# A change to a kernel

A Trainium2 kernel in raw Bass. Each change is traced through the code before it is run; then its result is given, and at the end why.

## The inputs

From the reference program:

~~~python
D_MODEL = 1024
BATCH = 1
SEQ = 256
DEPTH = 1
DEC_BATCH = 8
DEC_SEQ = 8
PAST_LEN = 1024
PAGE_SIZE = 128
GLA_HEADS = 4
GLA_DK = D_MODEL // 2 // GLA_HEADS
GLA_DV = D_MODEL // GLA_HEADS
GLA_LOWRANK = 16
GLA_GATE_NORM = 16.0
GLA_CHUNK = 16
MOBA_HEADS = 8
MOBA_HD = 64
MOBA_BLOCK = 256
MOBA_TOPK = 3
MOBA_QCHUNK = 16
ROPE_THETA = 10000.0
N_EXPERTS = 32
TOP_K = 4
D_FF = D_MODEL
SWIGLU_LIMIT = 7.0
SWIGLU_ALPHA = 1.702
MOE_BLOCK = 128
EPS = 1e-6
GLA_KW = GLA_HEADS * GLA_DK
GLA_VW = GLA_HEADS * GLA_DV
MOBA_W = MOBA_HEADS * MOBA_HD
IN_SPLITS = (GLA_KW, GLA_KW, GLA_VW, GLA_VW, GLA_LOWRANK, MOBA_W, MOBA_W, MOBA_W, D_MODEL, D_MODEL)
IN_WIDTH = 2 * GLA_KW + 2 * GLA_VW + GLA_LOWRANK + 3 * MOBA_W + 2 * D_MODEL
kernel_name = 'hybrid_gla_moba_moe_decode_step'
_drawn_inputs = setup_inputs
def setup_inputs(seed: int = 0) -> dict:
    key = jax.random.key(seed)
    ks = jax.random.split(key, 32)
    n_pages = PAST_LEN // PAGE_SIZE
    n_used = DEC_BATCH * n_pages
    n_pool = n_used + (n_used + 3) // 4
    def nrm(k, shape, scale):
        return jax.random.normal(k, shape, jnp.float32) * scale
    D = D_MODEL
    return {
        'x_prompt': nrm(ks[0], (BATCH, SEQ, D), 1.0),
        'x_sample': nrm(ks[1], (DEC_BATCH, DEC_SEQ, D), 1.0),
        'cache_k': nrm(ks[2], (DEPTH, n_pool, PAGE_SIZE, MOBA_HEADS, MOBA_HD), 1.0),
        'cache_v': nrm(ks[3], (DEPTH, n_pool, PAGE_SIZE, MOBA_HEADS, MOBA_HD), 1.0),
        'state_gla': nrm(ks[4], (DEPTH, DEC_BATCH, GLA_HEADS, GLA_DK, GLA_DV), 1.0),
        'page_table': jax.random.permutation(ks[5], n_pool)[:n_used].reshape(DEC_BATCH, n_pages).astype(jnp.int32),
        'c_prompt': nrm(ks[6], (BATCH, D), 1.0),
        'c_sample': nrm(ks[7], (DEC_BATCH, D), 1.0),
        'w_ada': nrm(ks[8], (DEPTH, D, 6 * D), D ** -0.5),
        'b_ada': nrm(ks[9], (DEPTH, 6 * D), 0.01),
        'g_norm1': 1.0 + nrm(ks[10], (DEPTH, D), 0.02),
        'w_in': nrm(ks[11], (DEPTH, D, IN_WIDTH), D ** -0.5),
        'w_gla_a2': nrm(ks[12], (DEPTH, GLA_LOWRANK, GLA_KW), GLA_LOWRANK ** -0.5),
        'b_gla_a2': nrm(ks[13], (DEPTH, GLA_KW), 0.1),
        'g_gla_head': 1.0 + nrm(ks[14], (DEPTH, GLA_DV), 0.02),
        'w_proj_gla': nrm(ks[15], (DEPTH, GLA_VW, D), GLA_VW ** -0.5),
        'w_proj_moba': nrm(ks[16], (DEPTH, MOBA_W, D), MOBA_W ** -0.5),
        'w_out': nrm(ks[17], (DEPTH, D, D), D ** -0.5),
        'g_norm2': 1.0 + nrm(ks[18], (DEPTH, D), 0.02),
        'w_router': nrm(ks[19], (DEPTH, D, N_EXPERTS), D ** -0.5),
        'b_router': nrm(ks[20], (DEPTH, N_EXPERTS), 0.01),
        'w_gate_up': nrm(ks[21], (DEPTH, N_EXPERTS, D, 2 * D_FF), D ** -0.5),
        'b_gate_up': nrm(ks[22], (DEPTH, N_EXPERTS, 2 * D_FF), 0.01),
        'w_down': nrm(ks[23], (DEPTH, N_EXPERTS, D_FF, D), D_FF ** -0.5),
        'b_down': nrm(ks[24], (DEPTH, N_EXPERTS, D), 0.01),
        'g_final': 1.0 + nrm(ks[25], (D,), 0.02),
    }
def setup_inputs(seed=0):
    import zlib
    import numpy as np
    out = dict(_drawn_inputs(seed))
    spreads = {}
    factors = {'g_norm1': 2.721,
     'g_gla_head': 3.607,
     'b_gate_up': 38.225,
     'b_down': 55.177,
     'g_final': 7.639,
     'g_norm2': 3.526,
     'b_router': 6.247}
    for name, (base, spread) in spreads.items():
        noise = np.random.default_rng([zlib.crc32(name.encode()), seed]).standard_normal(out[name].shape)
        drawn = base * np.exp(spread * noise) if base else spread * noise
        out[name] = __import__('jax').numpy.asarray(drawn.astype(out[name].dtype))
    for name, factor in factors.items():
        out[name] = (out[name] * factor).astype(out[name].dtype)
    return out
~~~

## The kernel

This version passes the check below. Parts that the changes do not touch are left out, as marked.

~~~python
from contextlib import ExitStack
import concourse.bass as bass
from concourse import mybir
F32 = mybir.dt.float32
I32 = mybir.dt.int32
U32 = mybir.dt.uint32
ACT = mybir.ActivationFunctionType
ALU = mybir.AluOpType
AX = mybir.AxisListType.X
P = 128
D = 1024
KD = D // P
NP_TOK, NB, LS = 256, 8, 8
NS_TOK = NB * LS
T = NP_TOK + NS_TOK
TILES = ((0, 128), (128, 128), (256, 64))
GH, DK, DV = 4, 128, 256
CH = 16
MH, HD = 8, 64
# ... lines 20 to 25 left out
LEVELS = (16, 32, 64)
CLAMP = 38.0 * GATE_NORM
EPS = 1e-6
NE, TOPK = 32, 4
BT = 64
# ... lines 31 to 37 stand in the diff
SLOT = 4096
RING = 6
PRE = 4
NMEM = 28248
V_BADA, V_G1, V_G2, V_BA2, V_GH = 0, 48, 56, 64, 68
# ... lines 43 to 45 left out
for _name, _n in (("ident", 128), ("ones", 128), ("gla_p", 512), ("gla_s", 64), ("rows_s", 8),
                  ("causal", 384), ("own", 512), ("cos", 96), ("sin", 96), ("before", 128), ("iota", 64), ("stack", 32),
                  ("tri", 16), ("scan", 320), ("row0", 64), ("half", 1)):
# ... lines 49 to 51 left out
def constants():
# ... lines 53 to 65 left out
    col = np.arange(64)[None, :]
    for b in range(NB):
        c["own"][:, 64 * b:64 * b + 64] = np.where((col // LS == b) & (col % LS <= r % LS), 0, NEG)
    half = HD // 2
    inv = (np.float32(1.0) / (np.float32(10000.0) ** (np.arange(half, dtype=np.float32) / np.float32(half)))).astype(np.float32)
    for t, (t0, n) in enumerate(TILES):
# ... lines 72 to 86 left out
class Steps:
    def __init__(self, engine, sem):
        self.engine, self.sem, self.fixed, self.local, self.loop, self.per = engine, sem, 0, 0, None, 0
    def link(self, ins):
        ins.then_inc(self.sem, 1)
        self.local += 1
        done = self.fixed + self.local
        self.engine.wait_ge(self.sem, done if self.loop is None else self.loop * self.per + done)
    def enter(self, loop, per):
        self.fixed, self.local, self.loop, self.per = self.fixed + self.local, 0, loop, per
    def leave(self, times):
        assert self.local == self.per, (self.local, self.per)
        self.fixed, self.local, self.loop = self.fixed + times * self.per, 0, None
def decoder_layer(nc, x_prompt, x_sample, cache_k, cache_v, state_gla, page_table, c_prompt, c_sample,
                  w_ada, b_ada, g_norm1, w_in, w_gla_a2, b_gla_a2, g_gla_head, w_proj_gla, w_proj_moba,
                  w_out, g_norm2, w_router, b_router, w_gate_up, b_gate_up, w_down, b_down, g_final, consts,
                  y_prompt, y_sample, k_prompt, v_prompt, gla_prompt, k_sample, v_sample, gla_sample):
    with ExitStack() as ctx:
        def sb(name, shape, dt=F32):
            return ctx.enter_context(nc.sbuf_tensor(name, shape, dt))
# ... lines 107 to 113 stand in the diff
        def part(base, at, *dims):
            n = 1
            for d in dims:
                n *= d
            v = base[:, at:at + n]
            if len(dims) == 2:
                v = v.rearrange("p (a b) -> p a b", b=dims[1])
            if len(dims) == 3:
                v = v.rearrange("p (a b c) -> p a b c", b=dims[1], c=dims[2])
            return v
        cst = mem[:, 0:NCST]
        def const(name):
            a, n = CST[name]
            return mem[:, a:a + n]
# ... lines 128 to 176 left out
        colC = part(mem, small + 104, 16)
        colD = part(mem, small + 120, 16)
        eps = part(mem, small + 136, 1)
# ... lines 180 to 198 left out
        m0 = o + 10752
        bias = [part(mem, m0, 3072), part(mem, m0 + 3072, 3072)]
        x_in = [part(mem, m0 + 6144, D), part(mem, m0 + 7168, D)]
        xeT = [part(mem, m0 + 8192, KD, BT), part(mem, m0 + 8704, KD, BT)]
        glu = part(mem, m0 + 9216, 512)
        lin = part(mem, m0 + 9728, 512)
        sig = part(mem, m0 + 10240, 512)
        act_m = part(mem, m0 + 10752, 512)
        actT = part(mem, m0 + 11264, 4, 2, BT)
        y_out = [part(mem, m0 + 11776, 512), part(mem, m0 + 12288, 512)]
        r0 = o + 5120
# ... lines 210 to 219 left out
        col = part(mem, r0 + 912, 3, NE)
        lg_f = part(mem, r0 + 1772, T)
        rtmp = part(mem, m0 + 9216, 3, TOPK, NE)
        row_k = part(mem, m0 + 9600, 3 * TOPK)
        col_k = part(mem, m0 + 9612, 3 * TOPK)
        row_oh = part(mem, m0 + 9624, 3 * TOPK, BT)
        col_oh = part(mem, m0 + 10392, 3 * TOPK, NCOL)
        asgf = part(mem, r0 + 1136, 3 * TOPK)
        gates = part(mem, r0 + 1148, 3, TOPK)
        gsum = part(mem, r0 + 1160, 3)
        xcmp = part(mem, r0 + 1164, NX, NE)
        gate_p = part(mem, o + 2560, D)
        gate_s = part(mem, o + 3584, D)
# ... lines 233 to 248 stand in the diff
        land = [sem(f"land{i}") for i in range(RING)]
        slot_used = sem("slot_used")
        s0_used = sem("s0_used")
        cst_in, vec_in, c_in, x_in_s, wsm_in, pt_in = (sem(n) for n in ("cst_in", "vec_in", "c_in", "x_land", "wsm_in", "pt_in"))
        dve_step, act_step, eps_sb = sem("dve_step"), sem("act_step"), sem("eps_sb")
        vecT_ps, vecT_sb, c_exp, c_silu, cT_ps, cT_sb = (sem(n) for n in ("vecT_ps", "vecT_sb", "c_exp", "c_silu", "cT_ps", "cT_sb"))
        xT_ps, xT_sb, sq_sb, ss_ps = (sem(n) for n in ("xT_ps", "xT_sb", "sq_sb", "ss_ps"))
        ada_ps, mod_rows, modT_ps, mod_done = (sem(n) for n in ("ada_ps", "mod_rows", "modT_ps", "mod_done"))
        hp_sb, h_done, hs_done, rms_sb = sem("hp_sb"), sem("h_done"), sem("hs_done"), sem("rms_sb")
        fm_ps, fm_sb, gr_sb, tm_ps, tm_sb = (sem(n) for n in ("fm_ps", "fm_sb", "gr_sb", "tm_ps", "tm_sb"))
        gla_d, gla_a, q128_sb = sem("gla_d"), sem("gla_a"), sem("q128_sb")
        kt_ps, kt_sb, km_sb, qm_sb, att_ps, att_sb, d_ps, s_new, o_part = (
            sem(n) for n in ("kt_ps", "kt_sb", "km_sb", "qm_sb", "att_ps", "att_sb", "d_ps", "s_new", "o_part"))
        o_sq, o_norm, ot_ps, ot_sb = (sem(n) for n in ("o_sq", "o_norm", "ot_ps", "ot_sb"))
        ms_ps, ms_max, ms_exp, mt_ps, mt_sb, mo_ps, mo_sb, mot_ps, mot_sb = (
            sem(n) for n in ("ms_ps", "ms_max", "ms_exp", "mt_ps", "mt_sb", "mo_ps", "mo_sb", "mot_ps", "mot_sb"))
        q_sb, kt2_ps, kt2_sb, cs_ps, cs_max, cs_exp, cp_ps, cp_a, cp_d, co_ps, co_sb, cot_ps, cot_sb = (
            sem(n) for n in ("q_sb", "kt2_ps", "kt2_sb", "cs_ps", "cs_max", "cs_exp", "cp_ps", "cp_a", "cp_d",
                             "co_ps", "co_sb", "cot_ps", "cot_sb"))
        pj_ps, pj_sb, sq2_sb, ss2_ps, rt_ps, h2t_ps, h2t_sb, h2_out = (
            sem(n) for n in ("pj_ps", "pj_sb", "sq2_sb", "ss2_ps", "rt_ps", "h2t_ps", "h2t_sb", "h2_out"))
        asg_in, lgf_ps, lgf_sb, picked, rank_ps, hot_sb, slots_ps, g_max, g_exp, ix_done, route_done = (
            sem(n) for n in ("asg_in", "lgf_ps", "lgf_sb", "picked", "rank_ps", "hot_sb", "slots_ps", "g_max", "g_exp",
                             "ix_done", "route_done"))
# ... lines 273 to 284 stand in the diff
        N_GQ, N_GK, N_TM, N_GR = 4, 5, (6, 8, 10, 12, 14), (16, 18)
        N_S0, N_BA, N_CACHE, N_PROJ = 21, 23, 27, 43
        N_PRE = 48
        w_in2 = w_in[0]
# ... lines 289 to 313 left out
        for half in range(2):
# ... lines 315 to 321 left out
        def wait_item(eng, n):
            eng.wait_ge(land[n % PRE], landed[n])
# ... lines 324 to 327 left out
        def _(sp):
# ... lines 329 to 395 left out
            def expert_slot(e, s):
                if s < PRE:
                    sp.dma_start(ring[:, s, :].rearrange("p (k n) -> p k n", k=2),
                                 w_gate_up[0, bass.ds(e, 1), 2 * P * s:2 * P * (s + 1), :].rearrange("o (k p) n -> p (o k) n", p=P)).then_inc(land[s], 16)
                else:
                    k = s - PRE
                    sp.dma_start(ring[:, s, :].rearrange("p (k n) -> p k n", k=4),
                                 w_down[0, bass.ds(e, 1), 4 * P * k:4 * P * (k + 1), :].rearrange("o (k p) n -> p (o k) n", p=P)).then_inc(land[s], 16)
            def expert_bias(e, par):
                sp.dma_start(bias[par][0:1, 0:2 * D], b_gate_up[0, bass.ds(e, 1), :]).then_inc(b_land[par], 16)
                sp.dma_start(bias[par][0:1, 2 * D:3 * D], b_down[0, bass.ds(e, 1), :]).then_inc(b_land[par], 16)
# ... lines 407 to 410 left out
            sp.dma_start(gfin, g_final.rearrange("(o d) -> o d", o=1).to_broadcast([P, D])).then_inc(gfin_in, 16)
            for t, (t0, n) in enumerate(TILES):
                sp.wait_ge(h2t_sb, 2 * t + 2)
                sp.dma_start(h2_rows[t0:t0 + n, :], h2_tok[0:n, t, :]).then_inc(h2_out, 16)
# ... lines 415 to 418 left out
            sp.wait_ge(zero_sb, 2)
# ... lines 420 to 434 left out
            with sp.If(n_extra > 0):
                with sp.Fori(0, NX) as i:
                    with sp.If(i < n_extra):
                        e = sp.value_load(eid[0:1, bass.ds(i, 1)], min_val=0, max_val=NE - 1)
                        sp.wait_ge(slot_used, (i + NE) * RING)
                        expert_bias(e, 0)
# ... lines 441 to 455 stand in the diff
            sp.wait_ge(v_out, 32)
            sp.wait_ge(gs_out, 16)
            sp.wait_ge(s0_used, 32)
        @block.tensor
        def _(pe):
            mm = nc.tensor.matmul
            def tr(out, in_, n=P):
                return nc.tensor.transpose(out, in_, ident[0:n, 0:n])
            pe.wait_ge(cst_in, 16)
            pe.wait_ge(vec_in, 80)
            tr(ps[:, 0, 0:NVEC], vraw[0:NVEC, :], NVEC).then_inc(vecT_ps, 1)
# ... lines 467 to 642 left out
            def prompt_scores(h):
# ... lines 644 to 646 left out
                bank = 2 + h % 2
# ... lines 648 to 656 left out
            def prompt_values(h):
# ... lines 658 to 660 left out
                bank, hs = 6 + h % 2, slice(h * HD, (h + 1) * HD)
# ... lines 662 to 797 left out
            for tt in range(3):
                nn, cols = TILES[tt][1], slice(NE * (tt + 1), 4 * NE)
# ... lines 800 to 804 left out
            pe.wait_ge(gate_x_sb, 1)
            for i in range(10):
                pe.wait_ge(h2t_sb, i + 3)
                for q in range(4):
                    m, cols = 4 * (i % 2) + q, slice(q * P, (q + 1) * P)
                    if i < 2:
                        last = mm(ps[:, (6 + i) % 4, cols], modT[:, 5, m, 0:1].to_broadcast([P, P]), ident, start=True, stop=True)
                    elif i < 4:
                        last = mm(ps[0:NS_TOK, (6 + i) % 4, cols], gate_x[:, m, :], ident, start=True, stop=True)
                    else:
                        t0, n = TILES[(i - 4) // 2]
                        last = tr(ps[0:n, (6 + i) % 4, cols], xT[:, m, t0:t0 + n])
                last.then_inc(h2t_ps, 1)
# ... lines 818 to 835 stand in the diff
                for s in range(PRE):
                    pe.wait_ge(land[s], weights + land0[s])
# ... lines 838 to 870 stand in the diff
                with pe.Fori(0, NX) as i:
# ... lines 872 to 881 stand in the diff
            act.wait_ge(c_in, 32)
            a.activation(cexp[0:9, :], craw[0:9, :], ACT.Exp, scale=-1.0).then_inc(c_exp, 1)
            for k in range(KD):
                act.wait_ge(xT_ps, k + 1)
                a.copy(xT[:, k, :], ps[:, 2 + k % 3, 0:T]).then_inc(xT_sb, 1)
# ... lines 887 to 889 left out
            a.activation(rstd, ps[:, 5, 0:T], ACT.Sqrt, scale=1.0 / D, bias=eps).then_inc(rms_sb, 1)
            def shifted(shift, before):
                for k in range(KD):
                    act.wait_ge(hp_sb, before + k + 1)
                    a.activation(hT[:, k, 0:NP_TOK], hT[:, k, 0:NP_TOK], ACT.Identity, bias=modT[:, shift, k, 0:1]).then_inc(h_done, 1)
            shifted(0, 0)
            for n in range(13):
                act.wait_ge(fm_ps, n + 1)
                bank = ps[:, n % 3, 0:T]
                if n == 0:
                    a.copy(gaT[0:16, :], bank[0:16, :]).then_inc(fm_sb, 1)
                elif n < 5:
                    a.copy(gqT[:, n - 1, :], bank).then_inc(fm_sb, 1)
                elif n < 9:
                    a.copy(gkT[:, n - 5, :], bank).then_inc(fm_sb, 1)
                else:
                    h = n - 9
                    a.activation(elT[:, h, :], bank, ACT.Identity, bias=vT[:, V_BA2 + h:V_BA2 + h + 1]).then_inc(fm_sb, 1)
# ... lines 908 to 910 left out
            a.activation(eqT, eqT, ACT.Ln, bias=1.0).then_inc(gla_a, 1)
            act.wait_ge(gla_d, 3)
            a.activation(ekT, eqT, ACT.Exp, scale=-1.0 / GATE_NORM).then_inc(act_step, 1)
            act.wait_ge(act_step, 2)
            a.activation(eqT, eqT, ACT.Exp, scale=1.0 / GATE_NORM).then_inc(act_step, 1)
            a.activation(e0T, bT, ACT.Exp, scale=1.0 / GATE_NORM).then_inc(gla_a, 1)
            act.wait_ge(gla_d, 4)
            a.activation(elT, elT, ACT.Exp, scale=1.0 / GATE_NORM).then_inc(gla_a, 1)
# ... lines 919 to 921 left out
            for n in range(21, 29):
                act.wait_ge(fm_ps, n + 1)
                which, p = divmod(n - 21, 4)
                a.copy((mqT, mkT)[which][:, p, :], ps[:, n % 3, 0:T]).then_inc(fm_sb, 1)
# ... lines 926 to 941 left out
            for h in range(MH):
# ... lines 943 to 949 left out
                for t, (c0, c1) in enumerate(((0, P), (P, 3 * P))):
                    last = a.activation(e[:, c0:c1], x[:, c0:c1], ACT.Exp, scale=HD ** -0.5, bias=colB[:, 2 * (h % 2) + t:2 * (h % 2) + t + 1],
                                        accum_out=colC[:, 2 * (h % 2) + t:2 * (h % 2) + t + 1])
# ... lines 953 to 961 left out
            def cache_keys(b):
                for jj in range(8):
                    act.wait_ge(kt2_ps, b * 8 + jj + 1)
                    f = jj % 2
                    a.copy(kTs[:, jj // 2, 512 * f:512 * f + 512], ps[:, jj % 4, :]).then_inc(kt2_sb, 1)
            def cache_exp(b):
# ... lines 968 to 975 left out
                a.copy(pto[0:NS_TOK, :], ps[0:NS_TOK, 2, 0:P]).then_inc(cp_a, 1)
# ... lines 977 to 982 left out
            a.activation(rstd, ps[:, 4, 0:T], ACT.Sqrt, scale=1.0 / D, bias=eps).then_inc(rms_sb, 1)
            shifted(3, KD)
            act.wait_ge(lgf_ps, 1)
            a.copy(lg_f, ps[:, 5, 0:T]).then_inc(lgf_sb, 1)
            for j in range(6):
# ... lines 988 to 990 left out
                a.copy(h2_tok[0:n, t, 512 * f:512 * f + 512], ps[0:n, j % 4, :]).then_inc(h2t_sb, 1)
# ... lines 992 to 994 left out
            last.then_inc(g_exp, 1)
            for i in range(10):
# ... lines 997 to 999 left out
                half = slice(512 * (i % 2), 512 * (i % 2) + 512)
                if i < 4:
                    n = P if i < 2 else NS_TOK
                    to = (gate_p if i < 2 else gate_s)[0:n, half]
                else:
# ... lines 1005 to 1055 stand in the diff
            st = Steps(dve, dve_step)
            link = st.link
            v.memset(eps, EPS).then_inc(eps_sb, 1)
            link(v.memset(scT, 0.0))
            dve.wait_ge(vecT_ps, 1)
# ... lines 1061 to 1074 left out
            def modulation(g):
# ... lines 1076 to 1079 left out
                for j in range(4):
                    src = ps[:, 7, :].rearrange("p (c r) -> p c r", c=4)[:, :, 32 * j:32 * j + 9]
                    add = vT[:, V_BADA + 16 * g + 4 * j:V_BADA + 16 * g + 4 * j + 4, None].to_broadcast([P, 4, 9])
# ... lines 1083 to 1086 left out
            def modulated(shift):
# ... lines 1088 to 1090 left out
                v.tensor_tensor(hs, hs, modT[:, shift, :, 1:9, None].to_broadcast([P, KD, NB, LS]), ALU.add).then_inc(hs_done, 1)
# ... lines 1092 to 1125 left out
                        last = v.tensor_tensor_scan(bT[:, h, :], const("scan"), elT[:, h, :], 0.0, ALU.mult, ALU.add)
# ... lines 1127 to 1159 left out
            for n in range(15):
                c, t = divmod(n, 3)
                rows = TILES[t][1]
                dve.wait_ge(tm_ps, n + 1)
                bank = ps[0:rows, 3 + t, :]
                if t == 2:
# ... lines 1166 to 1168 left out
                    if c in (2, 3):
                        link(last)
                        bank = raw[0:rows, :]
# ... lines 1172 to 1226 left out
            def gated(t):
                t0, n = TILES[t]
# ... lines 1229 to 1302 left out
            def queries(b):
                for hh in range(2):
                    rows = slice(64 * hh, 64 * hh + 64)
# ... lines 1306 to 1339 left out
            def cache_out(b):
                dve.wait_ge(cot_ps, b + 1)
                for hh in range(2):
                    rows = slice(64 * hh, 64 * hh + 64)
# ... lines 1344 to 1346 left out
            def projected(n):
                which, m = divmod(n, KD)
                dve.wait_ge(pj_ps, n + 1)
                bank = ps[:, n % 4, 0:T]
# ... lines 1351 to 1406 left out
                    last = v.tensor_scalar(oh[:, t, k, :], const("iota")[:, 0:NE], topf[:, t, k:k + 1], None, ALU.is_equal)
# ... lines 1408 to 1424 left out
            link(v.scalar_tensor_tensor(xtra, xend, float(NE - 1), xtra, ALU.add, ALU.subtract))
            v.scalar_tensor_tensor(pos, nblk, float(-BT), pos, ALU.mult, ALU.add)
            link(v.tensor_tensor(cnt, const("iota")[:, 0:NE], xtra, ALU.subtract))
            link(v.tensor_tensor(col, col, cnt[:, None, :].to_broadcast([P, 3, NE]), ALU.mult))
            v.tensor_tensor(rtmp, oh, pos[:, :, None, :].to_broadcast([P, 3, TOPK, NE]), ALU.mult)
            link(v.tensor_tensor(col, col, nblk, ALU.add))
            v.tensor_reduce(row_k.rearrange("p (t k) -> p t k", k=TOPK), rtmp, AX, ALU.add)
            link(v.tensor_tensor(col, col, xtra[:, None, :].to_broadcast([P, 3, NE]), ALU.add))
            link(v.tensor_tensor(rtmp, oh, col[:, :, None, :].to_broadcast([P, 3, TOPK, NE]), ALU.mult))
            v.tensor_tensor(row_oh, row_k[:, :, None].to_broadcast([P, 3 * TOPK, BT]), const("iota")[:, None, :].to_broadcast([P, 3 * TOPK, BT]), ALU.is_equal)
# ... lines 1435 to 1447 stand in the diff
            link(v.tensor_scalar(cnt[0:1, 0:NX], cnt[0:1, 0:NX], float(NE - 1), None, ALU.min))
            link(v.tensor_copy(cnt[0:1, NX:NX + 1], xend[0:1, NE - 1:NE]))
            v.tensor_copy(eid[0:1, :], cnt[0:1, 0:NX + 1]).then_inc(route_done, 1)
            dve.wait_ge(g_exp, 1)
            for t, (t0, n) in enumerate(TILES):
                last = v.reciprocal(gsum[0:n, t:t + 1], gsum[0:n, t:t + 1])
            link(last)
# ... lines 1455 to 1497 stand in the diff
            g.iota(asg[:].rearrange("p (t k) -> p t k", k=TOPK), pattern=[[P * TOPK, 3], [1, TOPK]], base=-FREE, channel_multiplier=TOPK).then_inc(asg_in, 1)
            pool.wait_ge(pt_in, 16)
            def value_pages(b, par):
                n = N_CACHE + 2 * par + 1
                for j in range(NPAGES):
                    page = pool.value_load(ptab[0:1, bass.ds(b * NPAGES + j, 1)], min_val=0, max_val=cache_k.shape[1] - 1)
                    pool.dma_start(item(n)[:, j, :], v_pages[bass.ds(page, 1)].rearrange("o s n -> s (o n)")).then_inc(v_land[par], 16)
# ... lines 1505 to 1507 left out
            with pool.Fori(1, NB // 2) as i:
                for par in range(2):
                    b = i * 2 + par
                    pool.wait_ge(co_ps, b - 1)
                    pool.sem_inc(turns, 1)
                    value_pages(b, par)
            pool.wait_ge(pj_sb, 24)
            for par in range(2):
                g.memset(bias[par], 0.0).then_inc(zero_sb, 1)
            for par in range(2):
                g.memset(x_in[par], 0.0).then_inc(zero_sb, 1)
            pool.wait_ge(ix_done, 1)
            pool.wait_ge(h2_out, 48)
            pool.wait_ge(zero_sb, 4)
            def gather(par, col, turn):
                g.tensor_copy(tok_col[0:BT, par:par + 1], tok_ix[0:BT, bass.ds(col, 1)]).then_inc(ix_sb, 1)
                pool.wait_ge(ix_sb, turn)
                pool.sem_inc(turns, 1)
# ... lines 1526 to 1549 stand in the diff
            n_extra = pool.value_load(eid[0:1, NX:NX + 1], min_val=0, max_val=NX)
# ... lines 1551 to 1577 stand in the diff
_OUTS = [(1, 256, 1024), (8, 8, 1024), (1, 1, 256, 8, 64), (1, 1, 256, 8, 64), (1, 1, 4, 128, 256),
         (1, 8, 8, 8, 64), (1, 8, 8, 8, 64), (1, 8, 4, 128, 256)]
def kernel(**inputs):
    import numpy as np
# ... lines 1582 to 1586 left out
    args = [nc.dram_tensor(n, a.shape, mybir.dt.from_np(a.dtype), kind="ExternalInput").ap() for n, a in arrays.items()]
# ... lines 1588 to 1591 left out
~~~

## The check

Each version is built for the chip and then run in the instruction-level simulator with its race detector on. The run must end, and the outputs must be finite and agree with the reference within bounds. A version can fail by a data race, a semaphore race, a deadlock, NaN or inf, wrong values, a read of memory that it has not written, or a refusal by the build. The simulator fills memory that was never written with NaN and refuses most reads of bytes that still belong to an earlier tile.

## Change 1, to the kernel above

~~~diff
--- before.py
+++ after.py
@@ -31,7 +31,6 @@
 NX = 19
 NCOL = 52
 FREE = 4096
-TAIL = (2, 0, 1)
 LIMIT, ALPHA = 7.0, 1.702
 C_GQ, C_GK, C_GV, C_GR, C_GA = 0, 512, 1024, 2048, 3072
 C_MQ, C_MK, C_MV, C_BA, C_BB = 3088, 3600, 4112, 4624, 5648
@@ -107,7 +106,6 @@
         def sem(name):
             return ctx.enter_context(nc.semaphore(name))
         h2_rows = nc.dram_tensor("h2_rows", [T, D], F32, kind="Internal").ap()
-        y_rows = nc.dram_tensor("y_rows", [T * TOPK * 2, D // 2], F32, kind="Internal").ap()
         ring = sb("ring", [P, RING, SLOT])
         mem = sb("mem", [P, NMEM])
         late = ring[:, PRE:RING, :].rearrange("p a b -> p (a b)")
@@ -233,16 +231,19 @@
         gate_x = part(mem, m0 + 8192, KD, NS_TOK)
         x_res = h2_tok
         gfin = part(mem, g0 + 6144, D)
-        ysum = part(mem, m0, 3, D)
+        gate_sl = part(mem, r0 + 2100, NCOL)
+        slot_oh = part(mem, m0 + 11016, 3 * TOPK, NCOL)
+        spread = [part(mem, o, T), part(mem, o + T, T)]
+        y_gated = part(mem, o + 2 * T, D)
+        tok_row = const("scan")
         ssq = part(mem, r0 + 2092, 3)
         rinv = part(mem, r0 + 2095, 3)
         topi = sb("topi", [P, 3, 8], U32)
         asg = sb("asg", [P, 3 * TOPK], I32)
         slots = sb("slots", [P, NCOL], I32)
         tok_ix = sb("tok_ix", [P, NCOL], I32)
-        row_ix = sb("row_ix", [P, NCOL], I32)
+        tok_f = sb("tok_f", [P, NCOL])
         tok_col = sb("tok_col", [P, 2], I32)
-        row_col = sb("row_col", [P, 2], I32)
         eid = sb("eid", [P, NX + 1], I32)
         ptab = sb("ptab", [P, NB * NPAGES], I32)
         ps = ctx.enter_context(nc.psum_tensor("ps", [P, 8, 512], F32))
@@ -273,12 +274,13 @@
         v_land = [sem("v_land0"), sem("v_land1")]
         x_land = [sem("xg_land0"), sem("xg_land1")]
         b_land = [sem("b_land0"), sem("b_land1")]
-        y_sent = [sem("y_sent0"), sem("y_sent1")]
         ix_sb, xe_ps, xe_sb, glu_sb, sig_sb, act_sb, at_ps, at_sb, y_sb = (
             sem(n) for n in ("ix_sb", "xe_ps", "xe_sb", "glu_sb", "sig_sb", "act_sb", "at_ps", "at_sb", "y_sb"))
-        dve_moe, zero_sb, moe_done, y_free, gfin_in, gate_x_sb, dve_tail, pool_tail = (
-            sem(n) for n in ("dve_moe", "zero_sb", "moe_done", "y_free", "gfin_in", "gate_x_sb", "dve_tail", "pool_tail"))
-        y_in, y1_sb, x3_sb, rms3_sb, rinv_sb, out_sb = ([sem(f"{w}{t}") for t in range(3)] for w in ("y_in", "y1_sb", "x3_sb", "rms3_sb", "rinv_sb", "out_sb"))
+        dve_moe, zero_sb, gfin_in, gate_x_sb, hot2_sb, gsl_ps, gsl_sb = (
+            sem(n) for n in ("dve_moe", "zero_sb", "gfin_in", "gate_x_sb", "hot2_sb", "gsl_ps", "gsl_sb"))
+        spread_sb, comb_ps, gated_sb, sum_sb, last_ps, last_sb = (
+            sem(n) for n in ("spread_sb", "comb_ps", "gated_sb", "sum_sb", "last_ps", "last_sb"))
+        x3_sb, rms3_sb, rinv_sb, out_sb = ([sem(f"{w}{t}") for t in range(3)] for w in ("x3_sb", "rms3_sb", "rinv_sb", "out_sb"))
         turns = sem("turns")
         k_out, v_out, gs_out, y_stored = (sem(n) for n in ("k_out", "v_out", "gs_out", "y_stored"))
         N_ADA = [[0, 1, 2, 3], [7, 9, 11, 13], [15, 17, 19, 20]]
@@ -441,15 +443,11 @@
                         for s in range(RING):
                             expert_slot(e, s)
                     sp.nop()
-            sp.wait_ge(moe_done, 1)
-            for t in TAIL:
-                t0, n = TILES[t]
-                sp.dma_start(ring[0:n, t, :], y_rows[t0 * 8:(t0 + n) * 8, :].rearrange("(p a) d -> p (a d)", a=8)).then_inc(y_in[t], 16)
             for t in (0, 1, 2):
                 t0, n = TILES[t]
                 sp.wait_ge(out_sb[t], 1)
                 out = y_prompt[0, t0:t0 + n, :] if t < 2 else y_sample.rearrange("b l d -> (b l) d")
-                sp.dma_start(out, ysum[0:n, t, :]).then_inc(y_stored, 16)
+                sp.dma_start(out, x_res[0:n, t, :]).then_inc(y_stored, 16)
             sp.wait_ge(gfin_in, 16)
             sp.wait_ge(y_stored, 48)
             sp.wait_ge(k_out, 32)
@@ -818,18 +816,18 @@
             pe.wait_ge(hot_sb, 1)
             for j in range(3 * TOPK):
                 nn = TILES[j // TOPK][1]
-                last = mm(ps[0:BT, 7, 0:NCOL], row_oh[0:nn, j, :], col_oh[0:nn, j, :], start=j == 0, stop=j == 3 * TOPK - 1)
+                last = mm(ps[0:BT, 7, 0:NCOL], row_oh[0:nn, j, :], slot_oh[0:nn, j, :], start=j == 0, stop=j == 3 * TOPK - 1)
             last.then_inc(slots_ps, 1)
-            def xe_transposes(par, n, gathered):
+            def xe_transposes(par, gathered):
                 pe.wait_ge(x_land[par], gathered)
                 pe.sem_inc(turns, 1)
                 for k in range(KD):
-                    last = tr(ps[:, par, k * BT:(k + 1) * BT], x_in[par][0:BT, k * P:(k + 1) * P], BT)
+                    last = tr(ps[:, 0, k * BT:(k + 1) * BT], x_in[par][0:BT, k * P:(k + 1) * P], BT)
                 last.then_inc(xe_ps, 1)
             def gate_up_bias(par, biases):
                 pe.wait_ge(b_land[par], biases)
                 for q in range(4):
-                    out = ps[64 * (q % 2):64 * (q % 2) + 64, 2 + 2 * (q // 2) + par, :]
+                    out = ps[64 * (q % 2):64 * (q % 2) + 64, 2 + q // 2, :]
                     mm(out, const("row0"), bias[par][:, 512 * q:512 * q + 512], start=True, stop=False)
             def gate_up(par, n, weights):
                 pe.wait_ge(xe_sb, n + 1)
@@ -838,33 +836,82 @@
                     w = ring[:, s, :].rearrange("p (k n) -> p k n", k=2)
                     for k in range(2):
                         for q in range(4):
-                            out = ps[64 * (q % 2):64 * (q % 2) + 64, 2 + 2 * (q // 2) + par, :]
+                            out = ps[64 * (q % 2):64 * (q % 2) + 64, 2 + q // 2, :]
                             last = mm(out, xeT[par][:, 2 * s + k, :], w[:, k, 512 * q:512 * q + 512], start=False, stop=s == 3 and k == 1)
                     last.then_inc(slot_used, 1)
-            def down(par, n, weights):
+            def down(par, n, weights, copied):
                 pe.wait_ge(act_sb, n + 1)
                 for c in range(4):
-                    last = tr(ps[:, 6, c * P:(c + 1) * P], act_m[:, c * P:(c + 1) * P])
+                    last = tr(ps[:, 1, c * P:(c + 1) * P], act_m[:, c * P:(c + 1) * P])
                 last.then_inc(at_ps, 1)
+                pe.wait_ge(xe_sb, copied)
                 for f in range(2):
-                    mm(ps[64 * f:64 * f + 64, 7, :], const("row0"), bias[par][:, 2048 + 512 * f:2560 + 512 * f], start=True, stop=False)
+                    mm(ps[64 * f:64 * f + 64, 0, :], const("row0"), bias[par][:, 2048 + 512 * f:2560 + 512 * f], start=True, stop=False)
                 pe.wait_ge(at_sb, n + 1)
                 for s in range(2):
                     pe.wait_ge(land[PRE + s], weights)
                     w = ring[:, PRE + s, :].rearrange("p (k n) -> p k n", k=4)
                     for k in range(4):
                         for f in range(2):
-                            last = mm(ps[64 * f:64 * f + 64, 7, :], actT[:, k, s, :], w[:, k, 512 * f:512 * f + 512], start=False, stop=s == 1 and k == 3)
+                            last = mm(ps[64 * f:64 * f + 64, 0, :], actT[:, k, s, :], w[:, k, 512 * f:512 * f + 512], start=False, stop=s == 1 and k == 3)
                     last.then_inc(slot_used, 1)
+            def combine(par, t, bank, done):
+                t0, n = TILES[t]
+                for f in range(2):
+                    rows = slice(64 * f, 64 * f + 64)
+                    last = mm(ps[0:n, bank + f, :], spread[par][rows, t0:t0 + n], y_out[par][rows, :], start=True, stop=True)
+                last.then_inc(done, 1)
+            def expert(par, n, turn):
+                pe.wait_ge(y_sb, n)
+                xe_transposes(1 - par, turn * 16)
+                pe.wait_ge(spread_sb, n)
+                for t in range(2):
+                    pe.wait_ge(gated_sb, n * 3 + (t - 4))
+                    combine(1 - par, t, 4 + 2 * ((1 - par + t) % 2), comb_ps)
+                down(par, n, (n + 1) * 16, n + 2)
+                pe.wait_ge(gated_sb, n * 3 - 2)
+                pe.sem_inc(turns, 1)
+                combine(1 - par, 2, 4 + 2 * ((3 - par) % 2), comb_ps)
+                gate_up_bias(1 - par, turn * 32)
+                gate_up(1 - par, n + 1, (n + 2) * 16)
             pe.wait_ge(ix_done, 1)
             pe.wait_ge(h2t_sb, 16)
-            with pe.Fori(0, NE // 2) as i:
-                for par in range(2):
-                    n = i * 2 + par
-                    gate_up_bias(par, (i + 1) * 32)
-                    xe_transposes(par, n, (i + 1) * 16)
-                    gate_up(par, n, (n + 1) * 16)
-                    down(par, n, (n + 1) * 16)
+            gate_up_bias(0, 32)
+            xe_transposes(0, 16)
+            gate_up(0, 0, 16)
+            pe.wait_ge(hot2_sb, 1)
+            for j in range(3 * TOPK):
+                nn = TILES[j // TOPK][1]
+                last = mm(ps[0:BT, 7, BT:BT + NCOL], row_oh[0:nn, j, :], col_oh[0:nn, j, :], start=j == 0, stop=j == 3 * TOPK - 1)
+            last.then_inc(gsl_ps, 1)
+            pe.wait_ge(xe_sb, 1)
+            xe_transposes(1, 16)
+            down(0, 0, 16, 2)
+            gate_up_bias(1, 32)
+            gate_up(1, 1, 32)
+            pe.wait_ge(y_sb, 1)
+            xe_transposes(0, 32)
+            pe.wait_ge(spread_sb, 1)
+            combine(0, 0, 4, comb_ps)
+            combine(0, 1, 6, comb_ps)
+            down(1, 1, 32, 3)
+            pe.wait_ge(gated_sb, 1)
+            combine(0, 2, 4, comb_ps)
+            gate_up_bias(0, 64)
+            gate_up(0, 2, 48)
+            with pe.Fori(0, NE // 2 - 2) as i:
+                expert(0, i * 2 + 2, i + 2)
+                expert(1, i * 2 + 3, i + 3)
+            expert(0, NE - 2, NE // 2)
+            n = NE - 1
+            pe.wait_ge(y_sb, n)
+            pe.wait_ge(spread_sb, n)
+            for t in range(2):
+                pe.wait_ge(gated_sb, 3 * n + t - 4)
+                combine(0, t, 4 + 2 * t, comb_ps)
+            down(1, n, (n + 1) * 16, n + 1)
+            pe.wait_ge(gated_sb, 3 * n - 2)
+            combine(0, 2, 4, comb_ps)
             pe.wait_ge(route_done, 1)
             n_extra = pe.value_load(eid[0:1, NX:NX + 1], min_val=0, max_val=NX)
             with pe.If(n_extra > 0):
@@ -872,10 +919,25 @@
                     with pe.If(i < n_extra):
                         n = i + NE
                         gate_up_bias(0, (i + (NE // 2 + 1)) * 32)
-                        xe_transposes(0, n, (i + (NE // 2 + 1)) * 16)
+                        pe.wait_ge(y_sb, n)
+                        xe_transposes(0, (i + (NE // 2 + 1)) * 16)
                         gate_up(0, n, (n + 1) * 16)
-                        down(0, n, (n + 1) * 16)
+                        down(0, n, (n + 1) * 16, n + 1)
+                        pe.wait_ge(y_sb, n + 1)
+                        pe.wait_ge(spread_sb, n + 1)
+                        pe.wait_ge(gated_sb, n * 3 - 3)
+                        combine(0, 0, 4, comb_ps)
+                        combine(0, 1, 6, comb_ps)
+                        pe.wait_ge(gated_sb, n * 3 - 2)
+                        pe.sem_inc(turns, 1)
+                        combine(0, 2, 4, comb_ps)
+                        pe.wait_ge(gated_sb, n * 3)
                     pe.nop()
+            pe.wait_ge(y_sb, NE)
+            pe.wait_ge(spread_sb, NE)
+            pe.wait_ge(gated_sb, 3 * (NE - 1))
+            for t in range(3):
+                combine(1, t, (4, 6, 2)[t], last_ps)
         @block.scalar
         def _(act):
             a = nc.scalar
@@ -1005,51 +1067,43 @@
                     n = TILES[(i - 4) // 2][1]
                     to = x_res[0:n, (i - 4) // 2, half]
                 a.copy(to, ps[0:n, (6 + i) % 4, :]).then_inc(h2t_sb, 1)
-            def expert(par, n):
+            def tokens_in(par, n):
                 act.wait_ge(xe_ps, n + 1)
-                a.copy(xeT[par], ps[:, par, :].rearrange("p (k n) -> p k n", n=BT)).then_inc(xe_sb, 1)
+                a.copy(xeT[par], ps[:, 0, :].rearrange("p (k n) -> p k n", n=BT)).then_inc(xe_sb, 1)
+            def sigmoid(n):
                 act.wait_ge(glu_sb, n + 1)
                 a.activation(sig, glu, ACT.Sigmoid, scale=ALPHA).then_inc(sig_sb, 1)
+            def act_rows(n):
                 act.wait_ge(at_ps, n + 1)
-                a.copy(actT, ps[:, 6, :].rearrange("p (c f n) -> p c f n", c=4, f=2)).then_inc(at_sb, 1)
-            with act.Fori(0, NE // 2) as i:
+                a.copy(actT, ps[:, 1, :].rearrange("p (c f n) -> p c f n", c=4, f=2)).then_inc(at_sb, 1)
+            tokens_in(0, 0)
+            with act.Fori(0, NE // 2 - 1) as i:
                 for par in range(2):
-                    expert(par, i * 2 + par)
+                    n = i * 2 + par
+                    sigmoid(n)
+                    tokens_in(1 - par, n + 1)
+                    act_rows(n)
+            sigmoid(NE - 2)
+            tokens_in(1, NE - 1)
+            act_rows(NE - 2)
+            sigmoid(NE - 1)
+            act_rows(NE - 1)
             act.wait_ge(route_done, 1)
             n_extra = act.value_load(eid[0:1, NX:NX + 1], min_val=0, max_val=NX)
             with act.If(n_extra > 0):
                 with act.Fori(0, NX) as i:
                     with act.If(i < n_extra):
-                        expert(0, i + NE)
+                        tokens_in(0, i + NE)
+                        sigmoid(i + NE)
+                        act_rows(i + NE)
                     act.nop()
-            for t in TAIL:
-                n = TILES[t][1]
-                act.wait_ge(y_in[t], 16)
-                for k in (range(TOPK) if t == 2 else (1,)):
-                    yk = ring[0:n, t, D * k:D * (k + 1)]
-                    a.activation(yk, yk, ACT.Copy, scale=gates[0:n, t, k:k + 1]).then_inc(y1_sb[t], 1)
-            for t in (0, 2, 1):
+            a.activation(colC[:, 0:1], eps, ACT.Sqrt)
+            for t in range(3):
                 n = TILES[t][1]
                 act.wait_ge(x3_sb[t], 1)
-                a.activation(ring[0:n, 3 + t, 0:D], ysum[0:n, t, :], ACT.Square, accum_out=ssq[0:n, t:t + 1]).then_inc(rms3_sb[t], 1)
+                a.activation(ring[0:n, 3 + t, 0:D], x_res[0:n, t, :], ACT.Square, accum_out=ssq[0:n, t:t + 1]).then_inc(rms3_sb[t], 1)
                 act.wait_ge(rms3_sb[t], 1)
                 a.activation(ssq[0:n, t:t + 1], ssq[0:n, t:t + 1], ACT.Sqrt, scale=1.0 / D, bias=eps[0:n]).then_inc(rms3_sb[t], 1)
-            act.wait_ge(rinv_sb[2], 1)
-            a.activation(ring[0:NS_TOK, 2, 0:D], ysum[0:NS_TOK, 2, :], ACT.Copy, scale=rinv[0:NS_TOK, 2:3]).then_inc(rms3_sb[2], 1)
-        def combined(v, eng, link, t):
-            n = TILES[t][1]
-            eng.wait_ge(y_in[t], 16)
-            eng.wait_ge(y1_sb[t], 1)
-            y = ring[0:n, t, :].rearrange("p (k d) -> p k d", k=TOPK)
-            acc = ysum[0:n, t, :]
-            link(v.scalar_tensor_tensor(acc, y[:, 0, :], gates[0:n, t, 0:1], y[:, 1, :], ALU.mult, ALU.add))
-            for k in range(2, TOPK):
-                link(v.scalar_tensor_tensor(acc, y[:, k, :], gates[0:n, t, k:k + 1], acc, ALU.mult, ALU.add))
-            link(v.tensor_tensor(acc, acc, gate_p[0:n, :], ALU.mult))
-            v.tensor_tensor(acc, acc, x_res[0:n, t, :], ALU.add).then_inc(x3_sb[t], 1)
-        def final_norm(v, t):
-            n = TILES[t][1]
-            v.scalar_tensor_tensor(ysum[0:n, t, :], ysum[0:n, t, :], rinv[0:n, t:t + 1], gfin[0:n, :], ALU.mult, ALU.mult).then_inc(out_sb[t], 1)
         @block.vector
         def _(dve):
             v = nc.vector
@@ -1435,13 +1489,16 @@
             link(v.tensor_reduce(col_k.rearrange("p (t k) -> p t k", k=TOPK), rtmp, AX, ALU.add))
             link(v.tensor_tensor(col_oh, col_k[:, :, None].to_broadcast([P, 3 * TOPK, NCOL]),
                                  const("iota")[:, None, 0:NCOL].to_broadcast([P, 3 * TOPK, NCOL]), ALU.is_equal))
-            v.tensor_tensor(col_oh, col_oh, asgf[:, :, None].to_broadcast([P, 3 * TOPK, NCOL]), ALU.mult).then_inc(hot_sb, 1)
+            v.tensor_tensor(slot_oh, col_oh, asgf[:, :, None].to_broadcast([P, 3 * TOPK, NCOL]), ALU.mult).then_inc(hot_sb, 1)
             dve.wait_ge(slots_ps, 1)
             for half in range(2):
                 last = v.tensor_scalar(slots[BT * half:BT * half + BT, :], ps[0:BT, 7, 0:NCOL], float(FREE), None, ALU.add)
             link(last)
-            v.tensor_scalar(tok_ix[0:BT, :], slots[0:BT, :], 2, None, ALU.logical_shift_right)
-            v.tensor_scalar(row_ix[:], slots[:], 2.0, const("half"), ALU.mult, ALU.add).then_inc(ix_done, 1)
+            v.tensor_scalar(tok_ix[:], slots[:], 2, None, ALU.logical_shift_right).then_inc(ix_done, 1)
+            dve.wait_ge(ix_done, 1)
+            v.tensor_copy(tok_f[:], tok_ix[:])
+            for b in range(T // 64):
+                v.tensor_scalar(tok_row[:, 64 * b:64 * b + 64], const("iota"), 64.0 * b, None, ALU.add)
             link(v.tensor_tensor(xcmp[0:1], xend[0:1, None, :].to_broadcast([1, NX, NE]),
                                  const("iota")[0:1, 0:NX, None].to_broadcast([1, NX, NE]), ALU.is_le))
             link(v.tensor_reduce(cnt[0:1, 0:NX], xcmp[0:1], AX, ALU.add))
@@ -1455,43 +1512,94 @@
             for t, (t0, n) in enumerate(TILES):
                 last = v.tensor_scalar(gates[0:n, t, :], gates[0:n, t, :], gsum[0:n, t:t + 1], None, ALU.mult)
             link(last)
-            def expert(par, n):
+            for t0, t1, n in ((0, 2, P), (2, 3, NS_TOK)):
+                js = slice(TOPK * t0, TOPK * t1)
+                g = gates[0:n, t0:t1, :].rearrange("p t k -> p (t k)")[:, :, None].to_broadcast([n, TOPK * (t1 - t0), NCOL])
+                last = v.tensor_tensor(col_oh[0:n, js, :], col_oh[0:n, js, :], g, ALU.mult)
+            last.then_inc(hot2_sb, 1)
+            def activated(n):
                 dve.wait_ge(slot_used, n * RING + PRE)
-                v.tensor_scalar(glu, ps[:, 2 + par, :], LIMIT, None, ALU.min).then_inc(glu_sb, 1)
-                v.tensor_scalar(lin, ps[:, 4 + par, :], LIMIT, -LIMIT, ALU.min, ALU.max).then_inc(dve_moe, 1)
+                v.tensor_scalar(glu, ps[:, 2, :], LIMIT, None, ALU.min).then_inc(glu_sb, 1)
+                v.tensor_scalar(lin, ps[:, 3, :], LIMIT, -LIMIT, ALU.min, ALU.max).then_inc(dve_moe, 1)
                 dve.wait_ge(dve_moe, n * 2 + 1)
                 dve.wait_ge(glu_sb, n + 1)
                 v.scalar_tensor_tensor(lin, lin, 1.0, glu, ALU.add, ALU.mult).then_inc(dve_moe, 1)
                 dve.wait_ge(dve_moe, n * 2 + 2)
                 dve.wait_ge(sig_sb, n + 1)
                 v.tensor_tensor(act_m, lin, sig, ALU.mult).then_inc(act_sb, 1)
+            def expert_rows(par, n):
                 dve.wait_ge(slot_used, n * RING + RING)
-                dve.wait_ge(y_free, n + 1)
-                v.tensor_copy(y_out[par], ps[:, 7, :]).then_inc(y_sb, 1)
-            with dve.Fori(0, NE // 2) as i:
+                v.tensor_copy(y_out[par], ps[:, 0, :]).then_inc(y_sb, 1)
+                v.tensor_scalar(spread[par], tok_row, tok_f[:, bass.ds(n, 1)], gate_sl[:, bass.ds(n, 1)], ALU.is_equal, ALU.mult).then_inc(spread_sb, 1)
+            def summed(t, bank):
+                n = TILES[t][1]
+                g = (gate_s if t == 2 else gate_p)[0:n, :]
+                return (v.tensor_tensor(y_gated[0:n, :].rearrange("p (f d) -> p f d", f=2), ps[0:n, bank:bank + 2, :],
+                                        g.rearrange("p (f d) -> p f d", f=2), ALU.mult),
+                        lambda: v.tensor_tensor(x_res[0:n, t, :], x_res[0:n, t, :], y_gated[0:n, :], ALU.add))
+            def add_rows(t, bank, tiles):
+                dve.wait_ge(comb_ps, tiles + 1)
+                dve.wait_ge(sum_sb, tiles)
+                first, second = summed(t, bank)
+                first.then_inc(gated_sb, 1)
+                dve.wait_ge(gated_sb, tiles + 1)
+                second().then_inc(sum_sb, 1)
+            activated(0)
+            dve.wait_ge(gsl_ps, 1)
+            for half in range(2):
+                last = v.tensor_copy(gate_sl[BT * half:BT * half + BT, :], ps[0:BT, 7, BT:BT + NCOL])
+            last.then_inc(gsl_sb, 1)
+            dve.wait_ge(gsl_sb, 1)
+            expert_rows(0, 0)
+            activated(1)
+            dve.wait_ge(comb_ps, 1)
+            first, second = summed(0, 4)
+            first.then_inc(gated_sb, 1)
+            dve.wait_ge(gated_sb, 1)
+            second().then_inc(sum_sb, 1)
+            add_rows(1, 6, 1)
+            expert_rows(1, 1)
+            add_rows(2, 4, 2)
+            with dve.Fori(0, NE // 2 - 1) as i:
                 for par in range(2):
-                    expert(par, i * 2 + par)
+                    n = i * 2 + (2 + par)
+                    activated(n)
+                    add_rows(0, 6 - 2 * par, n * 3 - 3)
+                    add_rows(1, 4 + 2 * par, n * 3 - 2)
+                    dve.wait_ge(comb_ps, n * 3 - 3)
+                    expert_rows(par, n)
+                    add_rows(2, 6 - 2 * par, n * 3 - 1)
+            dve.wait_ge(sum_sb, 3 * (NE - 1))
             dve.wait_ge(route_done, 1)
             n_extra = dve.value_load(eid[0:1, NX:NX + 1], min_val=0, max_val=NX)
             with dve.If(n_extra > 0):
                 with dve.Fori(0, NX) as i:
                     with dve.If(i < n_extra):
-                        expert(0, i + NE)
+                        n = i + NE
+                        activated(n)
+                        dve.wait_ge(comb_ps, n * 3 - 3)
+                        expert_rows(0, n)
+                        add_rows(0, 4, n * 3 - 3)
+                        add_rows(1, 6, n * 3 - 2)
+                        add_rows(2, 4, n * 3 - 1)
+                        dve.wait_ge(sum_sb, n * 3)
+                        dve.sem_inc(turns, 1)
                     dve.nop()
             dve.wait_ge(gfin_in, 16)
-            st = Steps(dve, dve_tail)
-            def row_rms(t):
+            for t in range(3):
+                dve.wait_ge(last_ps, t + 1)
+                first, second = summed(t, (4, 6, 2)[t])
+                first.then_inc(last_sb, 1)
+                dve.wait_ge(last_sb, t + 1)
+                if t:
+                    dve.wait_ge(x3_sb[t - 1], 1)
+                second().then_inc(x3_sb[t], 1)
+            for t in range(3):
+                n = TILES[t][1]
                 dve.wait_ge(rms3_sb[t], 2)
-                n = TILES[t][1]
                 v.reciprocal(rinv[0:n, t:t + 1], ssq[0:n, t:t + 1]).then_inc(rinv_sb[t], 1)
                 dve.wait_ge(rinv_sb[t], 1)
-            combined(v, dve, st.link, 0)
-            combined(v, dve, st.link, 1)
-            row_rms(0)
-            final_norm(v, 0)
-            row_rms(2)
-            row_rms(1)
-            final_norm(v, 1)
+                v.scalar_tensor_tensor(x_res[0:n, t, :], x_res[0:n, t, :], rinv[0:n, t:t + 1], gfin[0:n, :], ALU.mult, ALU.mult).then_inc(out_sb[t], 1)
         @block.gpsimd
         def _(pool):
             g = nc.gpsimd
@@ -1526,24 +1634,13 @@
                 pool.indirect_dma_start(out=x_in[par][0:BT, :], out_offset=None, in_=h2_rows,
                                         in_offset=bass.IndirectOffsetOnAxis(ap=tok_col[0:BT, par:par + 1], axis=0),
                                         bounds_check=T - 1, oob_is_err=False).then_inc(x_land[par], 16)
-            def scatter(par, col, turn):
-                g.tensor_copy(row_col[:, par:par + 1], row_ix[:, bass.ds(col, 1)]).then_inc(ix_sb, 1)
-                pool.wait_ge(ix_sb, turn)
-                pool.sem_inc(turns, 1)
-                pool.indirect_dma_start(out=y_rows, out_offset=bass.IndirectOffsetOnAxis(ap=row_col[:, par:par + 1], axis=0),
-                                        in_=y_out[par], in_offset=None, bounds_check=T * TOPK * 2 - 1, oob_is_err=False).then_inc(y_sent[par], 16)
-            pool.sem_inc(y_free, 2)
             gather(0, 0, 1)
             gather(1, 1, 2)
             with pool.Fori(0, NE // 2) as i:
                 for par in range(2):
                     n = i * 2 + par
-                    pool.wait_ge(y_sb, n + 1)
-                    scatter(par, n, n * 2 + 3)
                     pool.wait_ge(xe_ps, n + 1)
-                    gather(par, n + 2, n * 2 + 4)
-                    pool.wait_ge(y_sent[par], (i + 1) * 16)
-                    pool.sem_inc(y_free, 1)
+                    gather(par, n + 2, n + 3)
             pool.wait_ge(x_land[0], 16 * (NE // 2 + 1))
             pool.wait_ge(x_land[1], 16 * (NE // 2 + 1))
             pool.wait_ge(route_done, 1)
@@ -1551,27 +1648,10 @@
             with pool.If(n_extra > 0):
                 with pool.Fori(0, NX) as i:
                     with pool.If(i < n_extra):
-                        pool.wait_ge(y_sb, i + NE + 1)
-                        scatter(0, i + NE, i * 2 + 2 * NE + 3)
-                        gather(0, i + NE + 1, i * 2 + 2 * NE + 4)
-                        pool.wait_ge(y_sent[0], (i + (NE // 2 + 1)) * 16)
-                        pool.sem_inc(y_free, 1)
+                        pool.wait_ge(xe_ps, i + NE + 1)
+                        gather(0, i + NE + 1, i + NE + 3)
                         pool.wait_ge(x_land[0], (i + (NE // 2 + 2)) * 16)
                     pool.nop()
-            pool.nop().then_inc(moe_done, 1)
-            pool.wait_ge(g_exp, 1)
-            pool.wait_ge(gfin_in, 16)
-            link = Steps(pool, pool_tail).link
-            n = NS_TOK
-            y = ring[0:n, 2, :].rearrange("p (k d) -> p k d", k=TOPK)
-            acc = ysum[0:n, 2, :]
-            for k in range(1, TOPK):
-                pool.wait_ge(y1_sb[2], k + 1)
-                link(g.tensor_tensor(acc, y[:, 0, :] if k == 1 else acc, y[:, k, :], ALU.add))
-            link(g.tensor_tensor(acc, acc, gate_s[0:n, :], ALU.mult))
-            g.tensor_tensor(acc, acc, x_res[0:n, 2, :], ALU.add).then_inc(x3_sb[2], 1)
-            pool.wait_ge(rms3_sb[2], 3)
-            g.tensor_tensor(acc, y[:, 0, :], gfin[0:n, :], ALU.mult).then_inc(out_sb[2], 1)
 _INS = ['x_prompt', 'x_sample', 'cache_k', 'cache_v', 'state_gla', 'page_table', 'c_prompt', 'c_sample',
         'w_ada', 'b_ada', 'g_norm1', 'w_in', 'w_gla_a2', 'b_gla_a2', 'g_gla_head', 'w_proj_gla', 'w_proj_moba',
         'w_out', 'g_norm2', 'w_router', 'b_router', 'w_gate_up', 'b_gate_up', 'w_down', 'b_down', 'g_final']
~~~

### Trace

1. The hunks in order.
   - Globals and DRAM: `TAIL` and `y_rows` go.
   - Buffers: `ysum`, `row_ix` and `row_col` go. New are `gate_sl`, `slot_oh`, `spread`, `y_gated`, `tok_row` over `const("scan")`, and `tok_f`.
   - Semaphores: `y_sent`, `y_free`, `moe_done`, `y_in`, `y1_sb` and the tail pair go. New are `hot2_sb`, `gsl_ps`, `gsl_sb`, `spread_sb`, `comb_ps`, `gated_sb`, `sum_sb`, `last_ps`, `last_sb`.
   - sync: the `y_rows` load goes, and the result is stored from `x_res`.
   - tensor: the slot matmul reads `slot_oh`. Expert banks become 0 (xe and down), 1 (act transposes), 2 and 3 (gate/up), 4 to 7 (combine). A second one-hot matmul goes to bank 7, columns 64 to 115. Experts are software-pipelined.
   - scalar: `expert` is split in three, and the tail reads `x_res`.
   - vector: `slot_oh`, `tok_f`, `tok_row`, the gate-weighted `col_oh`, `activated`, `expert_rows`, `add_rows` and a new tail.
   - gpsimd: scatter and its waits go, only gathers remain.

2. Placement of `slot_oh`, in columns from `m0`.
   - `rtmp` is 3·4·32 = 384, so 9216..9600. `row_k` is 9600..9612 and `col_k` 9612..9624.
   - `row_oh` is 12·64 = 768, so 9624..10392. `col_oh` is 12·52 = 624, so 10392..11016.
   - `slot_oh` is 11016..11640, directly behind `col_oh` with no overlap.
   - The expert buffers in the same stretch are `glu` 9216..9728, `lin` 9728..10240, `sig` 10240..10752, `act_m` 10752..11264, `actT` 11264..11776 and `y_out` from 11776.
   - The one-hots therefore share bytes with the expert scratch, and the time of last use matters.

3. First one-hot matmul: it reads `row_oh` and `slot_oh`, then `last.then_inc(slots_ps, 1)`. The vector queue runs `dve.wait_ge(slots_ps, 1)` long before `activated(0)`. For `slot_oh`, the later writes to `act_m` and `actT` are covered by that wait.

4. Token indices. `slots` is written on both 64-partition halves, then linked. `tok_ix[:]` now covers all 128 partitions, and `dve.wait_ge(ix_done, 1)` precedes `tensor_copy(tok_f[:], tok_ix[:])`. `tok_row` gets T // 64 = 5 blocks of 64 = 320 columns, equal to the "scan" entry. Both are written before `expert_rows`, with several linked waits between. The gathers read `tok_ix[0:BT]` only, so this closes.

5. Second one-hot matmul. Does anything still hold `row_oh` and `col_oh` intact when it reads them?
   - vector order: `last.then_inc(hot2_sb, 1)`, then `activated(0)`, then `dve.wait_ge(gsl_ps, 1)`.
   - tensor order: `gate_up_bias(0, 32)`, `xe_transposes(0, 16)`, `gate_up(0, 0, 16)`, `pe.wait_ge(hot2_sb, 1)`, then twelve matmuls reading `row_oh[0:nn, j, :]` and `col_oh[0:nn, j, :]`, the last incrementing `gsl_ps`.
   - `activated(0)` waits on `slot_used` at 0·6 + 4 = 4. `gate_up(0, 0, 16)` increments once per slot for s = 0..3, so the value 4 arrives with the last gate/up matmul, before the one-hot matmuls.
   - The next vector instruction is `v.tensor_scalar(glu, ps[:, 2, :], ...)`, writing 9216..9728 on 128 partitions.
   - `row_oh` j = 0 is 9624..9688 and j = 1 is 9688..9752. Columns 9624..9728 are written by the vector engine while the tensor engine is free to read them.

6. Could another wait close it?
   - On the vector side, `hot2_sb` only says that the one-hots are ready; it is incremented before the overwrite and gives no return signal. `gsl_ps` is the return signal, but its wait follows the whole of `activated(0)`.
   - On the tensor side no wait makes the reads precede `glu`. The engines run their own streams and order only through semaphores, as the Trainium skill's architecture overview states.
   - `glu` is released by `slot_used` = 4, the very point at which the tensor queue reaches the twelve matmuls. The suspicion stands.

7. The same trip continues.
   - `lin` overwrites 9728..10240, inside `row_oh`, without a wait on `gsl_ps`.
   - scalar `sigmoid(0)` waits only for `glu_sb` 1 and writes `sig` 10240..10752, covering the end of `row_oh` and the first 360 columns of `col_oh`.
   - `act_m` then writes 10752..11264, covering the rest of `col_oh`.
   - None of these has seen `gsl_ps`. `gate_sl` could also come out corrupted, but the unordered accesses come first.

8. Prologue as a possible deadlock.
   - tensor: waits `xe_sb` 1, transposes expert 1 into bank 0, then `down(0, 0, 16, 2)` needs `act_sb` 1, `xe_sb` 2 and `at_sb` 1.
   - scalar: `tokens_in(0,0)`, `sigmoid(0)`, `tokens_in(1,1)`, `act_rows(0)` supply these in that order. vector: `activated(0)` supplies `act_sb`.
   - The second one-hot needs `hot2_sb`, which comes before `activated(0)`. No cycle forms.

9. Combine banks for n = 2, par 0.
   - tensor: tile 0 of expert 1 goes to bank 4 + 2·1 = 6 after `gated_sb` 2; tile 1 to bank 4 after `gated_sb` 3; tile 2 to bank 6 after `gated_sb` 4.
   - vector: `add_rows(0, 6, 3)`, `add_rows(1, 4, 4)`, `add_rows(2, 6, 5)`. Banks and order agree, and each reuse waits for the preceding read.
   - `y_out[0]` and `spread[0]` are rewritten after `comb_ps` n·3 − 3 = 3, which covers expert 0's three tiles.

10. Last trip. The vector loop ends at n = 31 with `add_rows(2, 4, 92)`, bringing `gated_sb` to 93. The final tensor wait is 3·31 = 93. The last combines use pairs 4, 6 and 2, matching `(4, 6, 2)[t]`. Bank 2 was last read in expert 31's `activated`, before its `act_sb`, which `down` awaited.

11. Gathers without the scatter. The one for n + 2 waits `xe_ps` n + 1, and the transposes waited for `x_land[par]`, so both `x_in[par]` and `tok_col` are finished with. Turn n + 3 follows the initial two. The regions under `spread` and `y_gated` at `o` have left-out owners, so no claim is made there.

12. Forecast. The pipeline counts and banks agree. The fault lies in the added second one-hot matmul: its operands occupy the `glu`, `lin`, `sig` and `act_m` bytes, and `slot_used` = 4 releases those writes with no order against the reads. It is missing on every schedule, and a race detector should report it first. Wrong gates would be only its consequence.

Verdict before the run: it fails with a data race (chance of passing: 4 in 100).

### Result

The version failed with a data race.

~~~text
RaceCondition: Single-core race (core 0)
WRITE(mem) without proper synchronization with prior op READ(mem) which is PE instruction #1859, but this WRITE is only synchronized with PE instructions through #1858.
Prior Instruction I-2944 :  PE Matmult wait:S[hot2_sb]>=1 out=[dt.float32@ps_set+3648:[[4096, 64], [1, 52]]] in=[dt.float32@mem_set+23697:[[28248, 128], [1, 52]], dt.float32@mem_set+22929:[[28248, 128], [1, 64]]] start_tensor_calc=True stop_tensor_calc=False tile_size=(128, 64) tile_position=(0, 0) 
Current Instruction I-5188 : DVE TensorScalarPtr wait:S[slot_used]>=4 out=[dt.float32@mem_set+22521:[[28248, 128], [1, 512]]] in=[dt.float32@ps_set+1024:[[4096, 128], [1, 512]], 7] op0=AluOpType.min reverse0=False op1=AluOpType.bypass reverse1=False apply_transpose=False is_tensor_scalar_addr=False is_scalar_tensor_tensor=False is_tensor_tensor_scan=False negate_second_output=False  update:S[glu_sb]++1
~~~

## Trying a fix

Steps 5 and 6 found it. PE #1859 reads `row_oh` at 22929 and `col_oh` at 23697; the DVE write at 22521 is `glu`, running to 23033. `slot_used` 4 reaches only #1858. A repair must put `gsl_ps` before `activated(0)`, which also covers step 7's writes.

~~~diff
--- before.py
+++ after.py
@@ -1545,6 +1545,6 @@
                 dve.wait_ge(gated_sb, tiles + 1)
                 second().then_inc(sum_sb, 1)
+            dve.wait_ge(gsl_ps, 1)
             activated(0)
-            dve.wait_ge(gsl_ps, 1)
             for half in range(2):
                 last = v.tensor_copy(gate_sl[BT * half:BT * half + BT, :], ps[0:BT, 7, BT:BT + NCOL])
~~~

The `glu`, `lin` and `act_m` writes now follow the last one-hot matmul; `sig` and `actT` follow through `glu_sb`, `act_sb` and `at_ps`. The risk is a deadlock, but `gate_up(0, 0, 16)` and the matmuls need only `hot2_sb` and expert 0's inputs, none of which waits for `activated(0)`. The `gate_sl` copies still come after the wait. What remains is a second fault that the early stop hid, perhaps under `spread` or in a later loop. Chance of passing: 82 in 100.

The patched version failed with a data race.

~~~text
RaceCondition: Single-core race (core 0)
WRITE(mem) without proper synchronization with prior op READ(mem) which is DVE instruction #1054, but this WRITE is only synchronized with DVE instructions through #1053.
Prior Instruction I-5455 : DVE TensorTensor wait:S[last_sb]>=1 out=[dt.float32@mem_set+10233:[[28248, 128], [1, 1024]]] in=[dt.float32@mem_set+10233:[[28248, 128], [1, 1024]], dt.float32@mem_set+3193:[[28248, 128], [1, 1024]]] op=AluOpType.add  update:S[x3_sb0]++1
Current Instruction I-5457 : DVE TensorTensor wait:S[last_ps]>=2 out=[dt.float32@mem_set+3193:[[28248, 128], [1, 1024]]] in=[dt.float32@ps_set+3072:[[4096, 128], [1, 1024]], dt.float32@mem_set+5113:[[28248, 128], [1, 1024]]] op=AluOpType.mult  update:S[last_sb]++1
~~~

### A second try, on top of the first

The first race is gone, and a second one that it hid shows in the new vector tail. Both instructions run on DVE. I-5455, #1054, is `second()` of t = 0: it adds `y_gated` at 3193 into `x_res` at 10233 and increments `x3_sb0`. I-5457 is the first half of t = 1: it writes `y_gated` at 3193 after `last_ps` 2 alone. The added `dve.wait_ge(x3_sb[t - 1], 1)` stands behind that write, since `summed` issues its multiply when called and defers only the add in the lambda. `last_sb` 1 precedes the add, so it proves nothing about that read. The wait has to stand before the call of `summed`, as `add_rows` already does with `sum_sb`. The prologue's first tile is followed by `add_rows(1, 6, 1)`, which waits likewise.

~~~diff
--- before.py
+++ after.py
@@ -1589,9 +1589,9 @@
             for t in range(3):
                 dve.wait_ge(last_ps, t + 1)
+                if t:
+                    dve.wait_ge(x3_sb[t - 1], 1)
                 first, second = summed(t, (4, 6, 2)[t])
                 first.then_inc(last_sb, 1)
                 dve.wait_ge(last_sb, t + 1)
-                if t:
-                    dve.wait_ge(x3_sb[t - 1], 1)
                 second().then_inc(x3_sb[t], 1)
             for t in range(3):
~~~

Each tail write of `y_gated` for t = 1 and t = 2 now follows the add that read the previous tile. The wait only moves earlier, and its increment comes from an add already issued, so no deadlock arises. The closing norm waits for `rms3_sb[t]` 2, which follows `x3_sb[t]` through the scalar engine. All expert trips lie ahead of this point in the run. Left are the stores and the values, where the gate-weighted combine has yet to be compared. Chance of passing: 90 in 100.

The patched version passed the check.

The run confirms both orders: `gsl_ps` before `activated(0)`, and `x3_sb[t - 1]` before the tail's rewrite of `y_gated`. It compares the values too, though the patched version was not run on a chip. The patch cures both faults and keeps the whole change. The first try's "must" is too strong: issuing the second one-hot matmuls ahead of `gate_up(0, 0, 16)` would put the increments that `slot_used` 4 counts after their reads and so also order the writes.

## Why change 1 failed

A write over bytes that an earlier instruction still has to read must be ordered after that read. Here that takes a wait that counts, directly or through other waits, an increment made after the read, and the messages report this order missing for both writes. The base kernel read its one-hots only before `slots_ps`, awaited ahead of expert work, and its vector tail had no shared `y_gated`: each tile had its own part of `ysum`. The Trainium skill's architecture page calls unsynchronised concurrent access a real hazard, so on a chip the first fault could corrupt the gate weights in `gate_sl` (not run). For the second fault nothing printed shows that a chip would give wrong values: both instructions stand in one in-order vector queue, and the message reports only the missing order.

The trace in hindsight. The forecast was right about the first race. Step 5 decided it, setting `slot_used` 4 against the matmuls issued later and finding columns 9624..9728 shared; step 6 ruled out `hot2_sb` and the late `gsl_ps` wait. One check is missing: step 10 looks at the last combines only for counts and banks, and does not compare the tail's order with that of `add_rows`. The second run reported that place once the first race was gone. Step 11 left the owners of the bytes under `spread` and `y_gated` open, as those lines are left out; the run of the patched version reports no race there.

To carry over. When a read of scratch shared with a later stage is added, on whatever engine, compare its place in its queue with the increments that release each overwriter. A return semaphore waited on after an overwrite does not order that overwrite, and the second message shows that the check asks for this order between two vector instructions as well.
